# A change to a kernel

A Trainium2 kernel in raw Bass. Each change is traced through the code before it is run; then its result is given, and at the end why.

## The inputs

From the reference program:

~~~python
D_MODEL = 1024
BATCH = 1
SEQ = 512
DEPTH = 2
CHUNK = 64
N_A_LAYERS = DEPTH // 2
N_B_LAYERS = DEPTH - N_A_LAYERS
GMLP_BLOCK = 128
GMLP_WIDTH = D_MODEL
GMLP_GROUPS = 8
GMLP_GROUP_DIM = GMLP_WIDTH // GMLP_GROUPS
ATTN_HEADS = 16
HEAD_DIM = D_MODEL // ATTN_HEADS
LEFT_CHUNKS = 8
BAND_CHUNKS = LEFT_CHUNKS + 1
BAND = BAND_CHUNKS * CHUNK
REL_CLIP = 256
FFN_HIDDEN = 4 * D_MODEL
RMS_EPS = 1e-6
LN_EPS = 1e-5
NEG_INF = -1e30
DEPTH_2 = 1
Q_BLOCK = 128
ROPE_THETA = 10000.0
EPS = 1e-6
GN_EPS = 1e-5
NEG_BIG = -1e30
A_HEADS = 8
A_HEAD_DIM = 64
IDX_HEADS = 8
IDX_DIM = 64
TOPK_MAX = 256
A_WIDTH = A_HEADS * A_HEAD_DIM
R_HEADS = 4
R_QK_DIM = 128
R_V_DIM = 256
R_WIDTH = R_HEADS * R_V_DIM
D_FF = 2816
PLE_DIM = 256
IN_WIDTH = sum(IN_SPLITS)
_drawn_inputs = setup_inputs
def setup_inputs(seed=0):
    out = dict(first_inputs(seed))
    for name, value in second_inputs(seed + 1).items():
        if name != "x":
            out[name + "_2"] = value
    return out
def setup_inputs(seed=0):
    import zlib
    import numpy as np
    out = dict(_drawn_inputs(seed))
    spreads = {}
    factors = {'a_ln_b': 6.324,
     'ffn1_norm_2': 8.0,
     'mix_norm_2': 4.918,
     'ret_gn_2': 8.0,
     'ffn2_norm_2': 8.0,
     'ple_norm_2': 64.0,
     'p_2': 3.166,
     'w_ple_gate_2': 4.689,
     'w_ple_proj_2': 3.167}
    for name, (base, spread) in spreads.items():
        noise = np.random.default_rng([zlib.crc32(name.encode()), seed]).standard_normal(out[name].shape)
        drawn = base * np.exp(spread * noise) if base else spread * noise
        out[name] = __import__('jax').numpy.asarray(drawn.astype(out[name].dtype))
    for name, factor in factors.items():
        out[name] = (out[name] * factor).astype(out[name].dtype)
    return out
~~~

## The kernel

This version passes the check below. Parts that the changes do not touch are left out, as marked.

~~~python
from contextlib import ExitStack, contextmanager
import concourse.bass as bass
from concourse import mybir
F32 = mybir.dt.float32
F32R = mybir.dt.float32r
I32 = mybir.dt.int32
ALU = mybir.AluOpType
ACT = mybir.ActivationFunctionType
AX = mybir.AxisListType.X
P = 128
SEQ = 512
D = 1024
DT = D // P
TT = SEQ // P
# ... lines 15 to 17 left out
HD = 64
# ... lines 19 to 39 left out
FIRST = {name: sum(n for _, n in PRODUCTS[:k]) for k, (name, _) in enumerate(PRODUCTS)}
UNITS = sum(n for _, n in PRODUCTS)
def weight_plan():
    full = UNIT
    last = groups_of(FFN_B)[-1] * P
# ... lines 45 to 50 left out
    assert sum(n * len(c) for n, c in plan) == UNITS
    return plan
def unit_widths():
    return [w for times, widths in weight_plan() for _ in range(times) for w in widths]
POOL_RANGES = ((256, 295),)
AHEAD = 8
# ... lines 57 to 62 stand in the diff
            return (u - zero) % (2 * SLOTS)
    out = FIRST["mix_out"]
    if u >= out:
# ... lines 66 to 85 left out
def loop(eng, times, counts):
    counts = [(c, per) for c, per in counts if per]
    starts = [c.n for c, _ in counts]
# ... lines 89 to 96 left out
def program(nc, xT, weights, gains, cols, bs, wsT, rel, pos, ident_d, decay, pT, out):
    with ExitStack() as ctx:
        def at(name, kb, shape, dt=F32):
            return nc.alloc_sbuf_tensor_at(name, shape, dt, offset=16512 + int(kb * 1024))
        H = at("H", 0, [P, DT, SEQ])
        M = at("M", 16, [P, DT, SEQ])
        VT = at("VT", 16, [P, TT, D])
# ... lines 104 to 115 left out
        AQIQ = at("AQIQ", 64, [P, 8, SEQ])
        AK = at("AK", 80, [P, SEQ])
        IK = at("IK", 82, [P, SEQ])
        AVW = at("AVW", 84, [P, TT, P])
        SC = at("SC", 86, [P, 1280])
        MK = at("MK", 91, [P, 1280])
# ... lines 122 to 137 left out
        WLX = [at(f"WLX{n}", kb, [P, UNIT], F32R) for n, kb in enumerate((188, 92, 192, 196))]
        R1 = at("R1", 144, [P, DT, SEQ])
        BIAS = at("BIAS", 144, [P, 4, SEQ])
        KQ = at("KQ", 152, [P, 4, SEQ])
# ... lines 142 to 151 left out
        YAL = at("YAL", 168, [P, 4, SEQ], F32R)
        T = at("T", 176, [P, 4, SEQ])
        SS = at("SS", 184, [P, SEQ])
# ... lines 155 to 163 stand in the diff
        ONES = at("ONES", 202.5, [P, P])
        GAIN = at("GAIN", 203, [P, 15 * DT])
        COL = at("COL", 203.5, [P, 3 * DT])
# ... lines 167 to 170 left out
        MV = at("MV", 204.25, [P, TT, 2])
        SD = at("SD", 204.3125, [P, 4])
        RSD = at("RSD", 204.375, [P, 4])
        HALVES = (slice(0, SEQ // 2), slice(SEQ // 2, SEQ))
        COS64, SIN64, COS128, SIN128 = (ROT[:, n, :] for n in range(4))
        PS = ctx.enter_context(nc.psum_tensor("PS", [P, 8, SEQ], F32))
        def sem(name):
            return ctx.enter_context(nc.semaphore(name))
# ... lines 179 to 202 left out
        to_act, act_out = sem("to_act"), sem("act_out")
# ... lines 204 to 206 left out
        s_done2, x_done, e_done = sem("pair_scores_done"), sem("pair_biased"), sem("pair_exp_done")
        p_done, t_done2, pt_done = sem("pair_probs_ready"), sem("pair_transposed"), sem("pair_probs_t_ready")
        pv_done2, o_high, o_low = sem("pair_values_done"), sem("pair_high_ready"), sem("pair_low_ready")
# ... lines 210 to 218 left out
        sums_inverted, first_scaled = sem("sparse_sums_inverted"), sem("sparse_first_scaled")
        ya_high, ya_low = sem("sparse_high_ready"), sem("sparse_low_ready")
# ... lines 221 to 242 left out
        def n_of(t):
            return P * (t + 1)
        def off(t):
            return P * (t * (t + 1) // 2)
# ... lines 247 to 255 left out
        def pool_splits(u):
            return u >= UNITS or any(first <= u < end for first, end in POOL_RANGES)
        block = ctx.enter_context(nc.Block())
        @block.sync
        def _(sp):
            split = Count(weights_split)
            u = column = 0
            for times, widths in weight_plan():
                per = sum(widths)
                def body(i):
                    c = column
                    for s, w in enumerate(widths):
# ... lines 268 to 285 left out
        @block.gpsimd
        def _(pool):
# ... lines 288 to 306 left out
            for first, end in POOL_RANGES:
# ... lines 308 to 310 left out
                while u < end:
                    same = 1
                    while u + same * SLOTS + SLOTS <= end and \
# ... lines 314 to 321 left out
                    else:
                        n = min(SLOTS, end - u)
                        split_units(u, n)
                        u += n
        @block.tensor
        def _(pe):
# ... lines 328 to 332 left out
            def product(tiles, xh, xl, ready=None, after=None):
# ... lines 334 to 339 left out
                for k in range(tiles):
                    if ready is not None:
                        pe.wait_ge(ready.sem, ready.now(back=tiles - 1 - k))
                    w = slice(k * P, k * P + P)
# ... lines 344 to 353 left out
            def together(*units, before_last=None, high=None):
                first = split.n - SLOTS
                deepest = max(tiles for tiles, *_ in units)
                for k in range(deepest):
                    if k == deepest - 1 and before_last:
                        before_last()
                    if high:
                        pe.wait_ge(xh_ready, high(k))
                        w = slice(k * P, k * P + P)
                        for s, (tiles, xh, xl, ready) in enumerate(units):
# ... lines 364 to 366 left out
                            for n, part in enumerate(weights_of(first + s)):
# ... lines 368 to 370 left out
                        for s, (tiles, xh, xl, ready) in enumerate(units):
# ... lines 372 to 376 left out
                    for s, (tiles, xh, xl, ready) in enumerate(units):
# ... lines 378 to 383 left out
                        if all(ready is not before for *_, before in units[:s]):
# ... lines 385 to 417 left out
            def token_major_half(ready=None, before_last=None, high_now=None):
                first = split.n
                for q in range(4):
# ... lines 421 to 424 left out
                    for kk in range(2):
# ... lines 426 to 431 left out
                        for passes in ((XH, high), (XH, low)), ((XL, high),):
                            if ready is not None and passes[0][0] is XL:
                                pe.wait_ge(ready.sem, ready.now(back=DT - 1 - k))
                            for j in range(TT):
                                tok = slice(j * P, j * P + P)
# ... lines 437 to 455 left out
            def spread(bank_):
                pe.wait_ge(ri_ready, ri.next())
                for j in range(TT):
                    last = nc.tensor.matmul(PS[:, bank_, j * P:j * P + P],
                                            RT[:, TT + j:TT + j + 1].to_broadcast([P, P]), IDENT[:],
# ... lines 461 to 481 left out
            def stat_and_spread(src):
# ... lines 483 to 485 left out
                for j in range(TT):
                    last = nc.tensor.matmul(PS[:, 4 + j // 2, j % 2 * P:j % 2 * P + P],
                                            RT[:, TT + j:TT + j + 1].to_broadcast([P, P]), IDENT[:],
# ... lines 489 to 510 left out
            def first_half():
                for k in range(DT):
                    q, w = k // 2, slice(k % 2 * SEQ, k % 2 * SEQ + SEQ)
# ... lines 514 to 529 left out
            def second_half():
                for q in range(4):
# ... lines 532 to 534 left out
                    for j in range(TT):
                        if q == 0 and j == 2:
                            pe.wait_ge(root_ready, 1)
                        for kk in range(2):
                            k = 2 * q + kk
                            w = slice(kk * SEQ, kk * SEQ + SEQ)
# ... lines 541 to 545 left out
            def gate_unit(f):
# ... lines 547 to 551 left out
                for k in range(DT):
                    last = three_passes(u % SLOTS, u, slice(k * P, k * P + P), XH, XL, k, k == DT - 1)
# ... lines 554 to 562 left out
            def spatial(g):
# ... lines 564 to 568 left out
                for n in range(TT):
                    last = nc.tensor.matmul(PS[:, 4 + g % 4, n * P:n * P + P], VT[:, n, g * P:g * P + P],
                                            WST[:, g, :], start=True, stop=True)
                last.then_inc(gate_done, 1)
            def out_pass(u, k):
# ... lines 574 to 576 left out
                w = slice(k * P, k * P + P)
# ... lines 578 to 618 left out
            def kq_tile(j):
# ... lines 620 to 625 left out
                last = three_passes(kq_bank(n), n, slice(k * P, k * P + P), xh, xl, k, k == DT - 1)
# ... lines 627 to 630 left out
            def out_high(n, k):
                w = slice(k * P, k * P + P)
# ... lines 633 to 635 left out
            def out_low(n, k):
                w = slice(k * P, k * P + P)
                return nc.tensor.matmul(PS[:, out_bank(n), :].rearrange("p (t n) -> p t n", t=TT),
                                        weights_of(n)[0][:, w], OL[:, :, w], start=False, stop=(k == DT - 1))
            def out_tile(j):
                n, k = (out0 + j % 2, j // 2) if j < 2 * DT - 2 else (out0 + 2, j - 2 * DT + 2)
                if k == 0:
                    pe.wait_ge(weights_split, n + 1 + SLOTS)
                    pe.wait_ge(evacuated, n + 1 if n != out0 + 1 else out0 + SLOTS)
                    if n == out0 + 2:
                        pe.wait_ge(o_low, DT - 1)
                pe.wait_ge(o_low, k + 1)
                out_high(n, k)
                out_low(n, k)
            def filler(j):
                if j < 2 * DT * DT:
# ... lines 652 to 702 stand in the diff
            pe.wait_ge(o_low, DT)
            for n in range(out0, out0 + 3):
                out_low(n, DT - 1).then_inc(units_done, 1)
# ... lines 706 to 728 left out
            def transpose_avw():
                pe.wait_ge(evacuated, avw + 1 + SLOTS)
                for j in range(TT):
                    last = nc.tensor.transpose(PS[:, 7, j * P:j * P + P], T[:, 2, j * P:j * P + P], IDENT[:])
                last.then_inc(avw_done, 1)
            def index_pair(m):
                t, a = divmod(m, PAIRS)
# ... lines 736 to 741 left out
                for hh in range(2):
                    r = slice(hh * HD, hh * HD + HD)
                    nc.tensor.matmul(PS[:, 4 + m % 2 * 2 + hh, 0:n_of(t)], AQIQ[r, 4 + a, t * P:t * P + P],
                                     IK[r, 0:n_of(t)], start=True, stop=True).then_inc(index_done, 1)
            def beside_heads(j):
                if j == 3:
                    transpose_avw()
                if j % 2 == 1 and 0 <= j // 2 - 1 < TT * PAIRS:
# ... lines 750 to 757 left out
            def two_bank_tile(u, k, evacuations):
# ... lines 759 to 761 left out
                last = three_passes(2 + u % 2, u, slice(k * P, k * P + P), XH, XL, k, k == DT - 1)
# ... lines 763 to 767 left out
            def ret_scores(h):
# ... lines 769 to 773 left out
                for k in range(TT):
                    at_ = 256 if k == 3 else 0
                    nc.tensor.matmul(PS[:, 4 + min(k, 2), at_:at_ + SEQ - k * P], R1[:, 2 * h + 1, k * P:k * P + P],
                                     R1[:, 2 * h, k * P:SEQ], start=True, stop=True).then_inc(ret_s, 1)
            def ret_values(h):
# ... lines 779 to 782 left out
                for t in range(TT):
                    pe.wait_ge(ret_p, TT * h + t + 1)
                    for k in range(t + 1):
                        last = nc.tensor.matmul(PS[:, t // 2, t % 2 * 256:t % 2 * 256 + 256],
                                                T[:, k, (t - k) * P:(t - k + 1) * P],
                                                VT[:, k, h * 256:h * 256 + 256], start=(k == 0), stop=(k == t))
                    last.then_inc(ret_y, 1)
            def ret_transposes(h):
                for c in range(2):
                    for t in range(TT):
                        if c == 0:
                            pe.wait_ge(ret_n, TT * h + t + 1)
                        last = nc.tensor.transpose(PS[:, ret_bank(c), t * P:t * P + P],
                                                   YN[:, t, c * P:c * P + P], IDENT[:])
                    last.then_inc(ret_t, 1)
            ret_scores(0)
            for h in range(4):
                ret_gate(2 * h)
                ret_values(h)
                ret_gate(2 * h + 1)
# ... lines 803 to 858 stand in the diff
                pe.wait_ge(evacuated, bank.next())
                for k in range(DT):
                    w = slice(k * P, k * P + P)
# ... lines 862 to 869 left out
            ya = Count(ya_low, 4)
# ... lines 871 to 889 left out
        @block.scalar
        def _(act):
# ... lines 892 to 894 left out
            ta, me = Count(to_act), Count(act_self)
            sp_ = Count(spread_ready)
            act.dma_start(GAIN[:], gains).then_inc(in_gain, 16)
            for dst, src in ((COL, cols), (IDENT, ident_d)):
# ... lines 899 to 901 left out
            def split_high(u, turn=0):
# ... lines 903 to 907 left out
                act.wait_ge(landed[slot], turn * 16 + 16 * (u // SLOTS + 1))
# ... lines 909 to 923 left out
            def pre_norm(gs, free, ready, evacuates=None, halves=False):
                act.wait_ge(units_done, free + SLOTS)
                for t in range(DT):
# ... lines 927 to 930 left out
                    for n, (g, dst) in enumerate(gs):
                        part = HALVES[1] if t == 0 and halves else slice(0, SEQ)
# ... lines 933 to 956 left out
            def ffn(first, tiles, gated, tables=False):
# ... lines 958 to 960 left out
                def plain_units(u, n, turn):
                    for s in range(n):
# ... lines 963 to 967 left out
                        split_high(u + s + AHEAD, turn)
                def gated_units(u, n, turn):
                    for s in range(n):
                        act.wait_ge(evacuated, ev.next())
                        S.activation(T[:, 1, :], T[:, 0, :], ACT.Silu).then_inc(act_out, 1)
                        split_high(u + 2 * s + AHEAD, turn)
                        ev.next()
                        act.wait_ge(to_act, ta.next())
                        passed()
                        S.activation(HH[:, s, :], T[:, 2, :], ACT.Copy).then_inc(act_out, 1)
                        split_high(u + 2 * s + 1 + AHEAD, turn)
                def down_units(u, turn, tables=False):
                    for s in range(DT):
                        act.wait_ge(evacuated, ev.next())
                        if tables and s < 4:
                            act.wait_ge(to_act, ta.next())
                            S.activation(ROT[:, (1, 0, 3, 2)[s], :], ANG[:, 0, :], ACT.Sin).then_inc(act_out, 1)
                        split_high(u + s + AHEAD, turn)
# ... lines 986 to 995 left out
            S.activation(RECX[:, 0:1], GAIN[:, 0:1], ACT.Copy)
# ... lines 997 to 1005 left out
            def gelu_values(half):
                act.wait_ge(units_done, (half + 1) * SLOTS + SLOTS)
                for j in range(TT):
                    S.activation(VT[:, j, half * SEQ:half * SEQ + SEQ], PS[:, half * 4 + j, :],
                                 ACT.Gelu_apprx_tanh, scale=RT[:, TT + j:TT + j + 1]).then_inc(evacuated, 1)
            def gated_high(g):
                act.wait_ge(to_act, 3 + g)
# ... lines 1013 to 1025 left out
            act.wait_ge(to_act, ta.next())
            S.activation(SD[:], MV[:, :, 1], ACT.Sqrt, bias=col(C_EPS5)).then_inc(act_out, 1)
            split_high(12)
            split_high(13)
            act.wait_ge(to_act, ta.next())
            for j in range(TT):
                S.activation(VT[:, j, :], VT[:, j, :], ACT.Identity, bias=NMX[:, j:j + 1],
                             scale=RSD[:, j:j + 1]).then_inc(v_normed, 1)
# ... lines 1034 to 1066 left out
            def load_bias(p):
                h = slice(2 * p, 2 * p + 2)
                to = slice(p % 2 * 2, p % 2 * 2 + 2)
                act.dma_start(BIAS[CH:P, to, :], rel[CH:P, h, :]).then_inc(in_bias[p % 2], 16)
                act.dma_start(BIAS[0:CH, to, 0:SEQ - CH], rel[0:CH, h, 0:SEQ - CH]).then_inc(in_bias[p % 2], 16)
# ... lines 1072 to 1083 stand in the diff
                if v is not None:
                    act.wait_ge(units_done, min(v - SLOTS + 1, FIRST["att_out"]) + SLOTS)
                    split_high(v)
            act.wait_ge(units_done, FIRST["att_kq"] + SLOTS)
# ... lines 1088 to 1108 stand in the diff
            branch_squares(FIRST["att_out"], m=M2)
            branch_root()
            split_high(FIRST["ffn_a1"] - 1 + AHEAD)
# ... lines 1112 to 1135 left out
            def relus(first, last):
                for n in range(first, last):
# ... lines 1138 to 1141 left out
                    S.activation(RELU[:, n % 4, 0:n_of(t)], PS[:, 4 + n % 4, 0:n_of(t)], ACT.Relu)\
                     .then_inc(relu_done, 1)
            relus(0, 12)
            for t in range(TT):
                swap_halves(5 + t, heads + 6 + t, 32)
                act.wait_ge(scores_masked, t + 1)
                if t:
                    c = slice(off(t), off(t) + n_of(t))
                    S.activation(MK[:, c], SC[:, c], ACT.Copy).then_inc(work_copied, 1)
# ... lines 1151 to 1160 left out
            for h in range(4):
                ret_silu(2 * h)
                act.wait_ge(ret_mv, h + 1)
                S.activation(SD[:], MV[:, :, 1], ACT.Sqrt, bias=col(C_EPS5)).then_inc(ret_sd, 1)
# ... lines 1165 to 1168 left out
                    S.activation(RH[:, f, :], PS[:, ret_bank(c), :], ACT.Copy, scale=gain(G_RET, f))\
                     .then_inc(ret_high, 1)
            first_step, last_step = DT * TT, DT * TT + PAIRS * TT
# ... lines 1172 to 1205 stand in the diff
            for f in range(DT):
                u = FIRST["merge"] + 3 * f
                S.activation(merge_gate(f), merge_gate(f), ACT.Sigmoid).then_inc(ga_ready, 1)
# ... lines 1209 to 1242 left out
            for t in range(DT):
                act.wait_ge(to_act, ta.next())
                act.dma_start(out[:, t, :], R2[:, t, :]).then_inc(out_written, 16)
            act.wait_ge(out_written, 16 * DT)
        @block.vector
        def _(dve):
# ... lines 1249 to 1264 left out
            def split_low(u, turn=0):
# ... lines 1266 to 1270 left out
                dve.wait_ge(high_split, turn * SLOTS + u + 1)
# ... lines 1272 to 1310 left out
            def post_and_pre(g_out, gs, m, end):
                branch_rinv()
                for n, half in enumerate(HALVES):
# ... lines 1314 to 1318 left out
                for t in range(1, DT + 1):
# ... lines 1320 to 1333 left out
                    if t == 1:
                        split_low(end - 1 + AHEAD)
            def branch(u, added, m=M, shift=0):
                for t in range(DT):
                    src = unit(shift)
                    for n, part in enumerate(HALVES if t == DT - 1 else (slice(0, SEQ),)):
# ... lines 1340 to 1351 left out
            def ffn(first, tiles, gated, tail, tables=False):
# ... lines 1353 to 1358 left out
                def plain_units(u, n, turn):
                    for s in range(n):
# ... lines 1361 to 1364 left out
                        split_low(u + s + AHEAD, turn)
                def gated_units(u, n, turn):
                    for s in range(n):
                        src = unit()
                        V.tensor_tensor(T[:, 0, :], src, RI[:], ALU.mult).then_inc(evacuated, 1)
                        split_low(u + 2 * s + AHEAD, turn)
# ... lines 1371 to 1374 left out
                        V.tensor_tensor(T[:, 2, :], T[:, 3, :], T[:, 1, :], ALU.mult).then_inc(to_act, 1)
                        low(s, 2)
                        split_low(u + 2 * s + 1 + AHEAD, turn)
                def down_units(u, turn, added, tables=False):
                    for s in range(DT):
# ... lines 1380 to 1386 left out
                        split_low(u + s + AHEAD, turn)
# ... lines 1388 to 1397 left out
            def rotation_tables(step):
# ... lines 1399 to 1419 left out
                if step < 4:
                    V.tensor_scalar(a, a, PI_DOWN, -PI_DOWN, ALU.min, ALU.max).then_inc(to_act, 1)
# ... lines 1422 to 1446 left out
            def value_stats(half):
                for j in range(TT):
                    dve.wait_ge(evacuated, half * TT + j + 1 + SLOTS)
                    V.bn_stats(BN[:, j, half, :], VT[:, j, half * SEQ:half * SEQ + SEQ]).then_inc(dve_self, 1)
# ... lines 1451 to 1457 left out
            for j in range(TT):
                dve.wait_ge(dve_self, me.now(back=TT - 1 - j))
                last = V.bn_aggr(MV[:, j, :], BN[:, j, :, :])
# ... lines 1461 to 1467 stand in the diff
            def gate_bias():
                dve.wait_ge(rows_done, 1)
# ... lines 1470 to 1472 left out
            def gate(g):
# ... lines 1474 to 1476 left out
                if g >= 2:
                    dve.wait_ge(to_act, 2 + g - 1)
# ... lines 1479 to 1485 left out
                V.tensor_tensor(R1[:, g, :], t, R1[:, g, :], ALU.mult).then_inc(to_act, 1)
# ... lines 1487 to 1519 left out
            def token_major(half, to):
                first = done.n
                dve.wait_ge(units_done, done.next(4))
                for j in range(TT):
                    V.tensor_scalar(VT[:, j, half * SEQ:half * SEQ + SEQ], PS[:, (first + j) % SLOTS, :],
                                    RT[:, 4 + j:5 + j], None, ALU.mult).then_inc(evacuated, 1)
            token_major(0, VT)
# ... lines 1527 to 1531 left out
            token_major(1, VT)
            link(V.memset(BIAS[0:CH, :, SEQ - CH:SEQ], NEG))
            kq0, out0 = FIRST["att_kq"], FIRST["att_out"]
            def take_k(p):
                dve.wait_ge(units_done, done.next())
                V.tensor_tensor(KQ[:, p % 2, :], PS[:, kq_bank(kq0 + 2 * p), :], RI[:], ALU.mult).then_inc(evacuated, 1)
            def take_q(p):
                dve.wait_ge(units_done, done.next())
                V.scalar_tensor_tensor(KQ[:, 2 + p % 2, :], PS[:, kq_bank(kq0 + 2 * p + 1), :], HD ** -0.5, RI[:], ALU.mult, ALU.mult)\
                 .then_inc(evacuated, 1)
            def low_output(p):
                dve.wait_ge(o_high, p + 1)
                t = slice(p * P, p * P + P)
                V.tensor_tensor(OL[:, :, t], PS[:, p % 2, :].rearrange("p (t n) -> p t n", t=TT),
                                OH[:, p, :].rearrange("p (t n) -> p t n", t=TT).bitcast(F32), ALU.subtract)\
                 .then_inc(o_low, 1)
# ... lines 1548 to 1574 stand in the diff
                if ahead_of(s) is not None:
                    split_low(ahead_of(s))
            low_output(DT - 1)
# ... lines 1578 to 1601 left out
            cosine_part(0, COS64, HD ** -0.5)
            for n in range(4):
                cosine_part(n + 1, COS64, HD ** -0.5 if n < 3 else 1.0)
                sine_part(n, AQIQ[:, 4 + n, :], SIN64, HD ** -0.5)
# ... lines 1606 to 1612 left out
            link(V.tensor_copy(AVW[:].rearrange("p t n -> p (t n)"), PS[:, 7, :]))
            V.tensor_scalar(AVW[:, :, HD:HD + 8], AVW[:, :, HD:HD + 8], 8 ** -0.5, None, ALU.mult)\
             .then_inc(index_ready, 1)
            dve.wait_ge(index_ready, 1)
            def index_adds(t, first, last):
                s = SC[:, off(t):off(t) + n_of(t)]
                for h in range(first, last):
                    n = 8 * t + h
                    w = AVW[:, t, HD + h:HD + h + 1]
                    dve.wait_ge(relu_done, n + 1)
                    if h == 0:
                        V.tensor_scalar(s, RELU[:, n % 4, 0:n_of(t)], w, None, ALU.mult).then_inc(index_added, 1)
                    else:
                        dve.wait_ge(index_added, n)
                        V.scalar_tensor_tensor(s, RELU[:, n % 4, 0:n_of(t)], w, s, ALU.mult, ALU.add)\
                         .then_inc(index_added, 1)
                if last == 8:
                    dve.wait_ge(index_added, 8 * t + 8)
                    V.memset(s[0:CH, n_of(t) - CH:n_of(t)], NEG).then_inc(scores_masked, 1)
            def take(first, rounds):
                for r in range(first, first + rounds):
# ... lines 1634 to 1636 left out
                    work = MK[:, off(t):off(t) + n_of(t)]
# ... lines 1638 to 1640 left out
            for t in range(TT):
                cosine_part(5 + t, COS64, HD ** -0.5)
# ... lines 1643 to 1646 left out
                sine_part(5 + t, AQIQ[:, t, :], SIN64, HD ** -0.5)
# ... lines 1648 to 1651 left out
            sine_part(9, AK[:], SIN64, 1.0)
# ... lines 1653 to 1658 left out
            token_major(0, VT)
            take(32, 9)
            token_major(1, VT)
            def mask(t):
                c = slice(off(t), off(t) + n_of(t))
                ok = SC[:, c]
                link(V.tensor_scalar(ok, ok, 0.5 * NEG, None, ALU.is_gt))
                if t:
                    link(V.scalar_tensor_tensor(ok, MK[:, c], 0.5 * TAKEN, ok, ALU.is_lt, ALU.mult))
                V.tensor_scalar(MK[:, c], ok, -NEG, NEG, ALU.mult, ALU.add).then_inc(dve_self, 1)
# ... lines 1669 to 1671 left out
            def ret_decay(h):
                for k in range(TT):
                    n, at_ = SEQ - k * P, 256 if k == 3 else 0
                    dve.wait_ge(ret_s, TT * h + (k + 1 if k < 2 else TT))
                    V.tensor_tensor(T[:, k, 0:n], PS[:, 4 + min(k, 2), at_:at_ + n], DECAY[:, h, 0:n],
# ... lines 1677 to 1681 left out
            def ret_norm(h):
# ... lines 1683 to 1688 left out
                for t in range(TT):
                    dve.wait_ge(dve_self, me.now(back=TT - 1 - t))
                    last = V.bn_aggr(MV[:, t, :], BN[:, t, 0, :])
                last.then_inc(ret_mv, 1)
                dve.wait_ge(ret_sd, h + 1)
                link(V.reciprocal(RSD[:], SD[:]))
                for t in range(TT):
                    V.tensor_scalar(YN[:, t, :], y[t], MV[:, t, 0:1], RSD[:, t:t + 1],
# ... lines 1697 to 1724 left out
            first_step, last_step = DT * TT, DT * TT + PAIRS * TT
            def sparse_low(p):
                dve.wait_ge(ya_high, p + 1)
# ... lines 1728 to 1754 stand in the diff
            split_low(ga0 + DT - 1 + SLOTS)
            for f in range(DT):
                u = FIRST["merge"] + 3 * f
# ... lines 1758 to 1787 left out
            for t in range(DT):
# ... lines 1789 to 1793 left out
                for n, part in enumerate(HALVES if t == DT - 1 else (slice(0, SEQ),)):
# ... lines 1795 to 1802 left out
            for t in range(DT):
                V.scalar_tensor_tensor(R2[:, t, :], H[:, t, :], gain(G_B_FINAL, t), PS[:, 5, :], ALU.mult, ALU.mult)\
                 .then_inc(to_act, 1)
# ... lines 1806 to 1831 left out
        first = 0
# ... lines 1833 to 1851 left out
    w, at = [], 0
# ... lines 1853 to 1919 left out
~~~

## The check

Each version is built for the chip and then run in the instruction-level simulator with its race detector on. The run must end, and the outputs must be finite and agree with the reference within bounds. A version can fail by a data race, a semaphore race, a deadlock, NaN or inf, wrong values, a read of memory that it has not written, or a refusal by the build. The simulator fills memory that was never written with NaN and refuses most reads of bytes that still belong to an earlier tile.

## Change 1, to the kernel above

~~~diff
--- before.py
+++ after.py
@@ -57,6 +57,23 @@
 WIDE = ((0, 96, 0), (116, 256, 112))
 SPARE = (28, 124, 188, 331)
 PAIRS = 4
+BLOCKS = ((3,), (2, 0), (1,))
+TILE_OF = tuple(t for block in BLOCKS for t in block)
+START_OF = tuple(sum(t + 1 for t in block[:n]) for block in BLOCKS for n in range(len(block)))
+BLOCK_OF = tuple(b for b, block in enumerate(BLOCKS) for _ in block)
+def block_steps(b):
+    p, i = divmod(b, len(BLOCKS))
+    first = p * len(TILE_OF) + sum(len(block) for block in BLOCKS[:i])
+    return range(first, first + len(BLOCKS[i]))
+def block_of(s):
+    return s // len(TILE_OF) * len(BLOCKS) + BLOCK_OF[s % len(TILE_OF)]
+def place_of(s):
+    t, start = TILE_OF[s % len(TILE_OF)], START_OF[s % len(TILE_OF)]
+    return t, slice(start * P, (start + t + 1) * P)
+def block_width(b):
+    return P * sum(t + 1 for t in BLOCKS[b % len(BLOCKS)])
+def column_of(s, hh):
+    return block_of(s) % 2 * 4 + (s - block_steps(block_of(s))[0]) * 2 + hh
 def weight_slot(u):
     for first, end, zero in WIDE:
         if first <= u < end:
@@ -155,9 +172,9 @@
         RI = at("RI", 186, [P, SEQ])
         PROB = at("PROB", 188, [P, 2, 2, SEQ])
         PROBT = at("PROBT", 196, [P, 2, SEQ])
-        NMX = at("NMX", 203.875, [P, 4])
-        SUMX = at("SUMX", 203.90625, [P, 4])
-        RECX = at("RECX", 203.9375, [P, 4])
+        NMX = at("NMX", 203.875, [P, 8])
+        SUMX = at("SUMX", 203.90625, [P, 8])
+        RECX = at("RECX", 203.9375, [P, 8])
         ROT = at("ROT", 188, [P, 4, SEQ])
         POS = at("POS", 200, [P, SEQ], I32)
         IDENT = at("IDENT", 202, [P, P])
@@ -652,51 +669,59 @@
                     kq_tile(j)
                 elif j < 2 * DT * DT + 3 * (DT - 1):
                     out_tile(j - 2 * DT * DT)
-            def pair_scores(s):
-                p, t = divmod(s, TT)
-                if t == 0:
+            def pair_scores(b):
+                p = b // len(BLOCKS)
+                first = block_steps(b)[0]
+                if b % len(BLOCKS) == 0:
                     pe.wait_ge(evacuated, kq0 + 2 * p + 2 + SLOTS)
-                if s:
-                    pe.wait_ge(x_done, 2 * s)
+                if b:
+                    pe.wait_ge(x_done, 2 * first)
+                for s in block_steps(b):
+                    t, place = place_of(s)
+                    for hh in range(2):
+                        r = slice(hh * HD, hh * HD + HD)
+                        nc.tensor.matmul(PS[:, 4 + hh, place], KQ[r, 2 + p % 2, t * P:t * P + P],
+                                         KQ[r, p % 2, 0:n_of(t)], start=True, stop=True).then_inc(s_done2, 1)
+            def pair_transposes(b):
+                end = block_steps(b)[-1] + 1
                 for hh in range(2):
-                    r = slice(hh * HD, hh * HD + HD)
-                    nc.tensor.matmul(PS[:, 4 + hh, 0:n_of(t)], KQ[r, 2 + p % 2, t * P:t * P + P],
-                                     KQ[r, p % 2, 0:n_of(t)], start=True, stop=True).then_inc(s_done2, 1)
-            def pair_transposes(s):
-                t = s % TT
-                for hh in range(2):
-                    pe.wait_ge(p_done, 2 * s + hh + 1)
-                    if s:
-                        pe.wait_ge(pt_done, 2 * s - 1 + hh)
+                    pe.wait_ge(p_done, 2 * end - 1 + hh)
+                    if b:
+                        pe.wait_ge(pt_done, 2 * b - 1 + hh)
+                    for k in range(block_width(b) // P):
+                        last = nc.tensor.transpose(PS[:, 6 + hh, k * P:k * P + P],
+                                                   PROB[:, b % 2, hh, k * P:k * P + P], IDENT[:])
+                    last.then_inc(t_done2, 1)
+            def pair_values(b):
+                p = b // len(BLOCKS)
+                pe.wait_ge(pt_done, 2 * b + 2)
+                if b % len(BLOCKS) == 0 and p >= 2:
+                    pe.wait_ge(o_low, p - 1)
+                for s in block_steps(b):
+                    t, place = place_of(s)
                     for k in range(t + 1):
-                        last = nc.tensor.transpose(PS[:, 6 + hh, k * P:k * P + P],
-                                                   PROB[:, s % 2, hh, k * P:k * P + P], IDENT[:])
-                    last.then_inc(t_done2, 1)
-            def pair_values(s):
-                p, t = divmod(s, TT)
-                pe.wait_ge(pt_done, 2 * s + 2)
-                if t == 0 and p >= 2:
-                    pe.wait_ge(o_low, p - 1)
-                for k in range(t + 1):
-                    for hh in range(2):
-                        last = nc.tensor.matmul(PS[hh * HD:hh * HD + HD, p % 2, t * P:t * P + P],
-                                                VT[:, k, (2 * p + hh) * HD:(2 * p + hh) * HD + HD],
-                                                PROBT[:, hh, k * P:k * P + P], start=(k == 0), stop=(k == t))
-                        if k == t:
-                            last.then_inc(pv_done2, 1)
-            steps = DT * TT
+                        for hh in range(2):
+                            at_ = place.start + k * P
+                            last = nc.tensor.matmul(PS[hh * HD:hh * HD + HD, p % 2, t * P:t * P + P],
+                                                    VT[:, k, (2 * p + hh) * HD:(2 * p + hh) * HD + HD],
+                                                    PROBT[:, hh, at_:at_ + P], start=(k == 0), stop=(k == t))
+                            if k == t:
+                                last.then_inc(pv_done2, 1)
+            blocks = DT * len(BLOCKS)
+            tiles_of_block = (6, 6, 4)
             for j in range(2 * DT + 2):
                 filler(j)
-            for s in range(steps + 1):
-                j = 2 * DT + 2 + 4 * s
-                if s < steps:
-                    pair_scores(s)
-                if s:
-                    pair_transposes(s - 1)
-                for n in range(4):
+            j = 2 * DT + 2
+            for b in range(blocks + 1):
+                if b < blocks:
+                    pair_scores(b)
+                if b:
+                    pair_transposes(b - 1)
+                for n in range(tiles_of_block[b % len(BLOCKS)]):
                     filler(j + n)
-                if s:
-                    pair_values(s - 1)
+                j += tiles_of_block[b % len(BLOCKS)]
+                if b:
+                    pair_values(b - 1)
             pe.wait_ge(o_high, DT)
             for n in range(out0, out0 + 3):
                 out_high(n, DT - 1)
@@ -803,56 +828,63 @@
                 if h < 3:
                     ret_scores(h + 1)
                 ret_transposes(h)
-            first_step, last_step = DT * TT, DT * TT + PAIRS * TT
-            def sparse_scores(s):
-                p, t = divmod(s - first_step, TT)
-                if s == first_step:
+            first_step = DT * TT
+            first_block, last_block = DT * len(BLOCKS), (DT + PAIRS) * len(BLOCKS)
+            def sparse_scores(b):
+                p = b // len(BLOCKS) - DT
+                if b == first_block:
                     pe.wait_ge(ret_p, 4 * TT)
-                pe.wait_ge(x_done, 2 * s)
-                for hh in range(2):
-                    r = slice(hh * HD, hh * HD + HD)
-                    nc.tensor.matmul(PS[:, 4 + hh, 0:n_of(t)], AQIQ[r, p, t * P:t * P + P],
-                                     AK[r, 0:n_of(t)], start=True, stop=True).then_inc(s_done2, 1)
-            def sparse_transposes(s):
-                t = (s - first_step) % TT
-                if s == first_step:
+                pe.wait_ge(x_done, 2 * block_steps(b)[0])
+                for s in block_steps(b):
+                    t, place = place_of(s)
+                    for hh in range(2):
+                        r = slice(hh * HD, hh * HD + HD)
+                        nc.tensor.matmul(PS[:, 4 + hh, place], AQIQ[r, p, t * P:t * P + P],
+                                         AK[r, 0:n_of(t)], start=True, stop=True).then_inc(s_done2, 1)
+            def sparse_transposes(b):
+                end = block_steps(b)[-1] + 1
+                if b == first_block:
                     pe.wait_ge(ret_low, DT)
                 for hh in range(2):
                     if hh == 0:
-                        pe.wait_ge(first_scaled, s - first_step + 1)
+                        pe.wait_ge(first_scaled, end - first_step)
                     else:
-                        pe.wait_ge(p_done, first_step + s + 1)
-                    pe.wait_ge(pt_done, 2 * s - 1 + hh)
+                        pe.wait_ge(p_done, first_step + end)
+                    pe.wait_ge(pt_done, 2 * b - 1 + hh)
+                    for k in range(block_width(b) // P):
+                        last = nc.tensor.transpose(PS[:, 6 + hh, k * P:k * P + P],
+                                                   PROB[:, b % 2, hh, k * P:k * P + P], IDENT[:])
+                    last.then_inc(t_done2, 1)
+            def sparse_values(b):
+                p = b // len(BLOCKS) - DT
+                pe.wait_ge(pt_done, 2 * b + 2)
+                if b % len(BLOCKS) == 0 and p >= 2:
+                    pe.wait_ge(ya_low, p - 1)
+                for s in block_steps(b):
+                    t, place = place_of(s)
                     for k in range(t + 1):
-                        last = nc.tensor.transpose(PS[:, 6 + hh, k * P:k * P + P],
-                                                   PROB[:, s % 2, hh, k * P:k * P + P], IDENT[:])
-                    last.then_inc(t_done2, 1)
-            def sparse_values(s):
-                p, t = divmod(s - first_step, TT)
-                pe.wait_ge(pt_done, 2 * s + 2)
-                if t == 0 and p >= 2:
-                    pe.wait_ge(ya_low, p - 1)
-                for k in range(t + 1):
-                    for hh in range(2):
-                        last = nc.tensor.matmul(PS[hh * HD:hh * HD + HD, p % 2, t * P:t * P + P],
-                                                AVW[:, k, 0:HD], PROBT[:, hh, k * P:k * P + P],
-                                                start=(k == 0), stop=(k == t))
-                        if k == t:
-                            last.then_inc(pv_done2, 1)
+                        for hh in range(2):
+                            at_ = place.start + k * P
+                            last = nc.tensor.matmul(PS[hh * HD:hh * HD + HD, p % 2, t * P:t * P + P],
+                                                    AVW[:, k, 0:HD], PROBT[:, hh, at_:at_ + P],
+                                                    start=(k == 0), stop=(k == t))
+                            if k == t:
+                                last.then_inc(pv_done2, 1)
             def gate_a_tile(j):
                 if j < DT * DT:
                     u = ga0 + j // DT
                     two_bank_tile(u, j % DT, u - 1)
-            for s in range(first_step, last_step + 1):
-                j = 4 * (s - first_step)
-                if s < last_step:
-                    sparse_scores(s)
-                if s > first_step:
-                    sparse_transposes(s - 1)
-                for n in range(4):
+            j = 0
+            for b in range(first_block, last_block + 1):
+                if b < last_block:
+                    sparse_scores(b)
+                if b > first_block:
+                    sparse_transposes(b - 1)
+                for n in range(tiles_of_block[b % len(BLOCKS)]):
                     gate_a_tile(j + n)
-                if s > first_step:
-                    sparse_values(s - 1)
+                j += tiles_of_block[b % len(BLOCKS)]
+                if b > first_block:
+                    sparse_values(b - 1)
             def branch_b_product():
                 u = split.n - SLOTS
                 pe.wait_ge(weights_split, split.next())
@@ -1072,12 +1104,12 @@
             def high_output(p):
                 act.wait_ge(pv_done2, 2 * TT * (p + 1))
                 S.activation(OH[:, p, :], PS[:, p % 2, :], ACT.Copy).then_inc(o_high, 1)
-            def probs_out(s):
-                n = n_of(s % TT)
+            def probs_out(b):
+                n, first = block_width(b), block_steps(b)[0]
                 for hh in range(2):
-                    act.wait_ge(t_done2, 2 * s + hh + 1)
-                    if s:
-                        act.wait_ge(pv_done2, 2 * s - 1 + hh)
+                    act.wait_ge(t_done2, 2 * b + hh + 1)
+                    if b:
+                        act.wait_ge(pv_done2, 2 * first - 1 + hh)
                     S.activation(PROBT[:, hh, 0:n], PS[:, 6 + hh, 0:n], ACT.Copy).then_inc(pt_done, 1)
             def split_ahead(s):
                 v = ahead_of(s)
@@ -1088,21 +1120,22 @@
             load_bias(0)
             load_bias(1)
             for s in range(DT * TT):
-                p, t = divmod(s, TT)
-                if t == 1 and p:
+                p, turn = divmod(s, TT)
+                b = block_of(s)
+                if turn == 1 and p:
                     high_output(p - 1)
-                if s:
-                    probs_out(s - 1)
+                if s and s == block_steps(b)[0]:
+                    probs_out(b - 1)
                 for hh in range(2):
-                    c = s % 2 * 2 + hh
+                    c = column_of(s, hh)
                     act.wait_ge(x_done, 2 * s + hh + 1)
-                    x = PROB[:, s % 2, hh, 0:n_of(t)]
+                    x = PROB[:, b % 2, hh, place_of(s)[1]]
                     S.activation(x, x, ACT.Exp, bias=NMX[:, c:c + 1], scale=-1.0,
                                  accum_out=SUMX[:, c:c + 1]).then_inc(e_done, 1)
-                if t == TT - 1 and p + 2 < DT:
+                if turn == TT - 1 and p + 2 < DT:
                     load_bias(p + 2)
                 split_ahead(s)
-            probs_out(DT * TT - 1)
+            probs_out(DT * len(BLOCKS) - 1)
             high_output(DT - 1)
             for v in (6, 7):
                 split_high(FIRST["att_out"] + v)
@@ -1172,34 +1205,35 @@
             def sparse_high(p):
                 act.wait_ge(pv_done2, 2 * (first_step + TT * (p + 1)))
                 S.activation(YAH[:, p, :], PS[:, p % 2, :], ACT.Copy).then_inc(ya_high, 1)
-            def sparse_probs_out(s):
-                n = n_of((s - first_step) % TT)
+            def sparse_probs_out(b):
+                n, first = block_width(b), block_steps(b)[0]
                 for hh in range(2):
-                    act.wait_ge(t_done2, 2 * s + hh + 1)
-                    act.wait_ge(pv_done2, 2 * s - 1 + hh)
+                    act.wait_ge(t_done2, 2 * b + hh + 1)
+                    act.wait_ge(pv_done2, 2 * first - 1 + hh)
                     S.activation(PROBT[:, hh, 0:n], PS[:, 6 + hh, 0:n], ACT.Copy).then_inc(pt_done, 1)
             def split_behind(m):
                 act.wait_ge(evacuated, ga0 + m + 1 + SLOTS)
                 split_high(ga0 + m + SLOTS)
             for s in range(first_step, last_step):
-                p, t = divmod(s - first_step, TT)
-                if t == 1 and p:
+                p, turn = divmod(s - first_step, TT)
+                b = block_of(s)
+                if turn == 1 and p:
                     sparse_high(p - 1)
-                if s > first_step:
-                    sparse_probs_out(s - 1)
+                if s > first_step and s == block_steps(b)[0]:
+                    sparse_probs_out(b - 1)
                 for hh in range(2):
-                    c = s % 2 * 2 + hh
+                    c = column_of(s, hh)
                     act.wait_ge(x_done, 2 * s + hh + 1)
-                    x = PROB[:, s % 2, hh, 0:n_of(t)]
+                    x = PROB[:, b % 2, hh, place_of(s)[1]]
                     S.activation(x, x, ACT.Exp, bias=NMX[:, c:c + 1], scale=-1.0,
                                  accum_out=SUMX[:, c:c + 1]).then_inc(e_done, 1)
                 act.wait_ge(sums_inverted, s - first_step + 1)
-                c = s % 2 * 2
-                x = PROB[:, s % 2, 0, 0:n_of(t)]
+                c = column_of(s, 0)
+                x = PROB[:, b % 2, 0, place_of(s)[1]]
                 S.activation(x, x, ACT.Copy, scale=RECX[:, c:c + 1]).then_inc(first_scaled, 1)
-                if t % 2 == 1 and s > first_step + 2:
+                if turn % 2 == 1 and s > first_step + 2:
                     split_behind((s - first_step - 3) // 2)
-            sparse_probs_out(last_step - 1)
+            sparse_probs_out(block_of(last_step - 1))
             sparse_high(PAIRS - 1)
             split_behind(DT - 1)
             ev.n = SLOTS + FIRST["merge"]
@@ -1461,7 +1495,7 @@
             last.then_inc(to_act, 1)
             dve.wait_ge(act_out, ao.next())
             link(V.reciprocal(RSD[:], SD[:]))
-            V.scalar_tensor_tensor(NMX[:], MV[:, :, 0], -1.0, RSD[:], ALU.mult, ALU.mult).then_inc(to_act, 1)
+            V.scalar_tensor_tensor(NMX[:, 0:TT], MV[:, :, 0], -1.0, RSD[:], ALU.mult, ALU.mult).then_inc(to_act, 1)
             sp_.next()
             dve.wait_ge(ri_copied, rc.next())
             done.n = FIRST["gmlp_u"] + SLOTS
@@ -1548,27 +1582,28 @@
             take_k(0)
             take_q(0)
             for s in range(DT * TT):
-                p, t = divmod(s, TT)
+                p, turn = divmod(s, TT)
+                b, (t, place) = block_of(s), place_of(s)
                 n = n_of(t)
-                if t == 0:
+                if turn == 0:
                     dve.wait_ge(in_bias[p % 2], 32 * (p // 2 + 1))
                 for hh in range(2):
-                    c = s % 2 * 2 + hh
+                    c = column_of(s, hh)
                     dve.wait_ge(s_done2, 2 * s + hh + 1)
-                    if s >= 2:
-                        dve.wait_ge(t_done2, 2 * s - 3 + hh)
-                    V.tensor_tensor_reduce(PROB[:, s % 2, hh, 0:n], PS[:, 4 + hh, 0:n],
+                    if b >= 2:
+                        dve.wait_ge(t_done2, 2 * b - 3 + hh)
+                    V.tensor_tensor_reduce(PROB[:, b % 2, hh, place], PS[:, 4 + hh, place],
                                            BIAS[:, p % 2 * 2 + hh, SEQ - n:SEQ],
                                            -1.0, 3e38, ALU.add, ALU.min, NMX[:, c:c + 1]).then_inc(x_done, 1)
-                if t == 1 and p < DT - 1:
+                if turn == 1 and p < DT - 1:
                     take_k(p + 1)
-                if t == 3 and p < DT - 1:
+                if turn == 3 and p < DT - 1:
                     take_q(p + 1)
-                if t == 1 and p:
+                if turn == 1 and p:
                     low_output(p - 1)
                 for hh in range(2):
-                    c = s % 2 * 2 + hh
-                    x = PROB[:, s % 2, hh, 0:n]
+                    c = column_of(s, hh)
+                    x = PROB[:, b % 2, hh, place]
                     dve.wait_ge(e_done, 2 * s + hh + 1)
                     link(V.reciprocal(RECX[:, c:c + 1], SUMX[:, c:c + 1]))
                     V.tensor_scalar(x, x, RECX[:, c:c + 1], None, ALU.mult).then_inc(p_done, 1)
@@ -1728,27 +1763,28 @@
                 V.tensor_tensor(YAL[:, p, :], PS[:, p % 2, :], YAH[:, p, :].bitcast(F32), ALU.subtract)\
                  .then_inc(ya_low, 1)
             for s in range(first_step, last_step):
-                p, t = divmod(s - first_step, TT)
+                p, turn = divmod(s - first_step, TT)
+                b, (t, place) = block_of(s), place_of(s)
                 n = n_of(t)
                 for hh in range(2):
-                    c = s % 2 * 2 + hh
+                    c = column_of(s, hh)
                     dve.wait_ge(s_done2, 2 * s + hh + 1)
-                    dve.wait_ge(t_done2, 2 * s - 3 + hh)
-                    V.tensor_tensor_reduce(PROB[:, s % 2, hh, 0:n], PS[:, 4 + hh, 0:n], MK[:, off(t):off(t) + n],
+                    dve.wait_ge(t_done2, 2 * b - 3 + hh)
+                    V.tensor_tensor_reduce(PROB[:, b % 2, hh, place], PS[:, 4 + hh, place], MK[:, off(t):off(t) + n],
                                            -1.0, 3e38, ALU.add, ALU.min, NMX[:, c:c + 1]).then_inc(x_done, 1)
-                if t % 2 == 0 and s > first_step:
+                if turn % 2 == 0 and s > first_step:
                     m = (s - first_step - 2) // 2
                     two_bank_unit(ga0 + m, merge_gate(m))
-                if t == 1 and p:
+                if turn == 1 and p:
                     sparse_low(p - 1)
-                c = s % 2 * 2
+                c = column_of(s, 0)
                 dve.wait_ge(e_done, 2 * s + 1)
                 V.reciprocal(RECX[:, c:c + 1], SUMX[:, c:c + 1]).then_inc(sums_inverted, 1)
                 dve.wait_ge(e_done, 2 * s + 2)
-                x = PROB[:, s % 2, 1, 0:n]
+                x = PROB[:, b % 2, 1, place]
                 link(V.reciprocal(RECX[:, c + 1:c + 2], SUMX[:, c + 1:c + 2]))
                 V.tensor_scalar(x, x, RECX[:, c + 1:c + 2], None, ALU.mult).then_inc(p_done, 1)
-                if t % 2 == 1 and s > first_step + 2:
+                if turn % 2 == 1 and s > first_step + 2:
                     split_low(ga0 + (s - first_step - 3) // 2 + SLOTS)
             two_bank_unit(ga0 + DT - 1, merge_gate(DT - 1))
             sparse_low(PAIRS - 1)
~~~

### Trace

1. The diff, hunk by hunk.
- Helpers: `BLOCKS` packs tiles of a pair as (3), (2,0), (1); block, place, width and column functions follow.
- `NMX`, `SUMX`, `RECX` grow from 4 to 8 columns.
- Tensor queue, pair part: scores, transposes and values go by block; banks 4/5, 6/7, 0/1; `s_done2`, `x_done`, `p_done`, `t_done2`, `pt_done`, `pv_done2`; fillers run 6, 6, 4.
- Tensor queue, sparse part: the same, with `first_scaled` and gate tiles.
- Scalar: `probs_out` goes by block; Exp uses `place_of` and `column_of`. The sparse part matches.
- Vector: `NMX[:, 0:TT]` in the norm; reductions and scaling use places; `t_done2` waits go by block.

2. Helper values. `TILE_OF` = (3,2,0,1), `START_OF` = (0,0,3,0), `BLOCK_OF` = (0,1,1,2). `block_steps(0)` = {0}, (1) = {1,2}, (2) = {3}, (3) = {4}, (24) = {32}. Places: step 0 has 0:512, step 1 has 0:384, step 2 has 384:512, step 3 has 0:256. Widths are 512, 512, 256. Each place fits one 512-column bank.

3. Small columns. `column_of` gives 0,1 for step 0; 4,5 for step 1; 6,7 for step 2; 0,1 for step 3; 4,5 for step 4. The maximum is 7. Eight fp32 are 32 bytes, 0.03125 KiB: `NMX` ends at 203.90625, `SUMX` at 203.9375, `RECX` at 203.96875. The printed `MV` starts at 204.25; the allocations in lines 167 to 170 are left out. The norm's `MV[:, :, 0]` has 4 columns and now meets `NMX[:, 0:TT]`, also 4.

4. Is `PROB[:, b % 2]` rewritten too early? The reduction of block b waits `t_done2 >= 2 * b - 3 + hh`. Transposes of b-2 bring the count to 2(b-2)+hh+1, the same number. At b = 2 this is 1 and 2; at b = 24 it is 45 and 46. In block 1 both steps write disjoint columns of one buffer. Ordered.

5. Do transposes see finished probabilities? For b = 1, `end` = 3 and the waits are `p_done >= 5` and 6, which step 2 posts. In the sparse part `p_done` starts at 64 and gains one per step; b = 25 has end = 35, and the wait is 32+35 = 67 = 64+3. `first_scaled >= 3` matches three steps. For banks 6/7, `pt_done >= 2 * b - 1 + hh` is the copy of b-1. All widths transposed were written by the steps of that block.

6. `PROBT` reuse. `probs_out(b)` waits `pv_done2 >= 2 * first - 1 + hh`. For b = 2, first = 3, giving 5 and 6, the last values of step 2. Values read `at_` = place.start + k*P: step 2 reads 384:512, inside the copied 512. The matmul output goes to `t * P`, so all four tiles of a pair are filled after 8 increments, and `high_output` still waits `2 * TT * (p + 1)`.

7. Progress. In iteration b the Tensor queue needs `x_done` of the previous block, which the Vector queue posts step by step, each step's before that step's Exp wait. Scalar runs `probs_out(b-1)` at the first step of b, after transposes of b-1 became possible, before its Exps. Fillers for pair p: start 16p+18; after block 0, 16p+24, so unit 2p+2 is complete for `take_k(p+1)` at turn 1; after block 2, 16p+34, past 16p+31 needed by `take_q`. Total 18+128+6 = 152 covers 128+21 = 149. Output tiles with k = 6 fall in iteration 22, where `o_low >= 7` comes from step 29, which needs values of block 20, issued in iteration 21. Gate tiles total 4*16 = 64. No cycle appears in printed lines; `ahead_of` is left out.

8. Banks 4 and 5 within the two-step block. The tensor code is
`for s in block_steps(b)` … `nc.tensor.matmul(PS[:, 4 + hh, place], ...).then_inc(s_done2, 1)`.
For b = 1 the only score waits come before the loop: `x_done >= 2` (first = 1). The four matmuls then are:
- step 1, hh 0: bank 4, columns 0:384, `s_done2` becomes 3;
- step 1, hh 1: bank 5, columns 0:384, becomes 4;
- step 2, hh 0: bank 4, columns 384:512, becomes 5;
- step 2, hh 1: bank 5, columns 384:512, becomes 6.

9. The Vector queue at step 1, hh 0 waits `s_done2 >= 2 * s + hh + 1` = 3, and `if b >= 2` adds nothing. It then runs `tensor_tensor_reduce` reading `PS[:, 4, 0:384]`. Does anything hold the third matmul, which writes `PS[:, 4, 384:512]`, until that read ends? The third matmul waits on nothing after `x_done >= 2`; step 1's read would post 3. Does anything hold the read until the third matmul ends? That would take `s_done2 >= 5`, and the wait is 3. The pair is unordered both ways. The same holds for bank 5: the read waits for 4 and the write posts 6.

10. Do disjoint columns excuse it? Both accesses cover all 128 partitions of the same bank. The Trainium skill's page on PSUM says Tensor writes and Vector reads of one bank and quadrant at once raise a collision even at disjoint columns, and that guarding must be by bank and quadrant, not address. The old code had one matmul per bank between `x_done` waits, so it never opened this window. `ret_scores` also puts two products (k = 2 and 3) in bank 6, but there `ret_decay` waits `(k + 1 if k < 2 else TT)`, so both are finished before either is read. The new block lacks that form.

11. Can the overlap be real in time? After step 1, hh 0 finishes, the read of 384 columns from PSUM takes about (120+384)/0.96 = 525 ns by the skill's cost table. The bank 5 read follows it, while the Tensor queue goes on to the step 2 products with no wait. Exact matmul timing for fp32 is not stated, but an overlap in one of the two banks is likely, and the ordering is missing in any case.

12. Repetition. Blocks 4, 7, … 22 repeat it, and in the sparse part block 25 does: score wait `x_done >= 66`, reads after `s_done2 >= 67`, second bank 4 write posting 69. Other banks: 6/7 get one increment after all transposes, and 0/1 are read only after a whole pair.

13. Forecast: the counters, places and progress agree, so values would be right if only bytes mattered. The fault met first is at step 1 of the first pair: a Vector read of bank 4 or 5 against the step 2 score matmul into the same bank, unordered. The race detector should report this bank conflict. What remains uncertain is whether it judges by bank or only by bytes.

Verdict before the run: it fails with a data race (chance of passing: 17 in 100).

### Result

The version failed with a data race.

~~~text
PsumBankConflict: PSUM bank conflict (core 0): DVE READ(PS) and the earlier PE WRITE(PS) both use PSUM bank 4, partitions 0-31, and nothing orders them: the earlier instruction is PE instruction #2481 and engine DVE is only synchronized with PE instructions through #2479.
Prior Instruction I-3039 :  PE Matmult out=[dt.float32@PS_set+2432:[[4096, 128], [1, 128]]] in=[dt.float32@KQ_92_set:[[2048, 64], [1, 128]], dt.float32@KQ_92_set+1024:[[2048, 64], [1, 128]]] start_tensor_calc=True stop_tensor_calc=True tile_size=(64, 128) tile_position=(0, 0)  update:S[pair_scores_done]++1
Current Instruction I-15314 : DVE TENSOR_TENSOR_REDUCE_ADD_MIN wait:S[pair_scores_done]>=3 out=[dt.float32@PROB_107_set+1024:[[2048, 128], [1, 384]], dt.float32@NMX_109_set+4:[[8, 128], [1, 1]]] in=[dt.float32@PS_set+2048:[[4096, 128], [1, 384]], dt.float32@BIAS_91_set+128:[[2048, 128], [1, 384]], 300000000000000000000000000000000000000, -1] isa_opcode=174 verify=True op_name=TENSOR_TENSOR_REDUCE_ADD_MIN rd1_en=True subdim=0 shape=CustomDveShape.TTSS imm2=0.0 row=1 perf_max=0 stateful=False 
~~~

## Trying a fix

Step 9 found it: DVE, holding only `pair_scores_done` >= 3 (PE #2479), reads bank 4 while PE #2481 writes offset 2432, columns 384:512. Each read must count its block's last product in that bank: 5 or 6 here. Step 12's sparse reads need the same.

~~~diff
--- before.py
+++ after.py
@@ -1590,5 +1590,5 @@
                 for hh in range(2):
                     c = column_of(s, hh)
-                    dve.wait_ge(s_done2, 2 * s + hh + 1)
+                    dve.wait_ge(s_done2, 2 * block_steps(b)[-1] + hh + 1)
                     if b >= 2:
                         dve.wait_ge(t_done2, 2 * b - 3 + hh)
@@ -1769,5 +1769,5 @@
                 for hh in range(2):
                     c = column_of(s, hh)
-                    dve.wait_ge(s_done2, 2 * s + hh + 1)
+                    dve.wait_ge(s_done2, 2 * block_steps(b)[-1] + hh + 1)
                     dve.wait_ge(t_done2, 2 * b - 3 + hh)
                     V.tensor_tensor_reduce(PROB[:, b % 2, hh, place], PS[:, 4 + hh, place], MK[:, off(t):off(t) + n],
~~~

Step 1 now waits for 5 and 6, so both products of a bank are finished before its first read; the next block's products still wait for `x_done`. The Tensor queue issues all four products with no wait between them, so the higher counts bring no cycle. One-step blocks keep their counts. The remaining risk is a second fault in the left-out `ahead_of`, or in the small tensors' placement, but the printed counters agree, so a pass is likely. Chance of passing: 88 in 100.

The patched version passed the check.

The pass confirms that the higher counts close the reported conflict with progress intact; the patched version was not run on a chip. The patch cures the fault. No run tests the sparse hunk alone. It gives up the overlap of step 1's read with step 2's product in the same bank. "Each read must count" is too strong: an `x_done` wait on the Tensor queue before step 2's products would order them too.

## Why change 1 failed

The deciding rule is in the Trainium skill's PSUM page: ordering is by bank and quadrant, not by address. By that page an actual overlap on a chip raises `PSUM_COLLISION` and can corrupt reads even at disjoint columns, so a run on a chip can give wrong values too.

The same Vector wait stood in the passing kernel. There each step wrote each score bank once, and `pe.wait_ge(x_done, 2 * s)` held the next write until the read had ended.

The trace in hindsight. Steps 8 to 10 decided it, and they hold.

One side count is false. Step 7 says "Output tiles with k = 6 fall in iteration 22". That holds for filler tiles 140 and 141, but the third output unit's k = 6 is tile 148, in iteration 24. Progress is unaffected.

Step 12's sparse claim recounts correctly, and the patched version changes that wait too, though no run shows its conflict.

The result settles step 13's doubt: the checker judges by bank, not only by bytes. Step 11's overlap in time stays an estimate. The progress check left `ahead_of` unseen, as step 7 said; the patched version's run ended.

To carry over. When a change packs a second matmul into a PSUM bank behind a single reuse wait, check that each Vector or Scalar access of that bank is ordered against every matmul into the same bank and quadrant, not only the one whose columns it touches. Either the access waits for the last of these matmuls, or each later matmul waits for the access.
